# A change to a kernel

A Trainium2 kernel in raw Bass. Each change is traced through the code before it is run; then its result is given, and at the end why.

## The inputs

From the reference program:

~~~python
D_MODEL = 1024
BATCH = 1
SEQ = 512
DEPTH = 1
MIX_WIDTH = D_MODEL
GMLP_WIDTH = MIX_WIDTH // 2
RWKV_WIDTH = MIX_WIDTH - GMLP_WIDTH
HEAD_DIM = 64
GMLP_HEADS = GMLP_WIDTH // HEAD_DIM
RWKV_HEADS = RWKV_WIDTH // HEAD_DIM
CHUNK = 128
DECAY_LORA = 32
ICLR_LORA = 32
GATE_LORA = 96
RWKV_PROJ = 3 * RWKV_WIDTH + DECAY_LORA + ICLR_LORA + GATE_LORA
IN_WIDTH = 2 * GMLP_WIDTH + RWKV_PROJ
N_GROUPS = 4
EXPERTS_PER_GROUP = 8
N_EXPERTS = N_GROUPS * EXPERTS_PER_GROUP
TOP_K = 2
EXPERT_HIDDEN = 512
MOE_BLOCK = 128
RMS_EPS = 1e-6
LN_EPS = 1e-5
GN_EPS = 64e-5
DEPTH_2 = 2
PLE_DIM = 256
N_EVEN = (DEPTH_2 + 1) // 2
N_ODD = DEPTH_2 // 2
SSD_HEADS = 16
SSD_HEAD_DIM = 64
SSD_INNER = SSD_HEADS * SSD_HEAD_DIM
SSD_GROUPS = 2
SSD_HPG = SSD_HEADS // SSD_GROUPS
SSD_STATE = 128
SSD_CONV = 4
SSD_CHUNK = 128
SSD_XBC = SSD_INNER + 2 * SSD_GROUPS * SSD_STATE
SC_DIM = 1024
SC_CONV = 3
MIX_IN = SSD_INNER + SSD_XBC + SSD_HEADS + 3 * SC_DIM
MIX_OUT = SSD_INNER + SC_DIM
def setup_inputs(seed=0):
    out = dict(first_inputs(seed))
    for name, value in second_inputs(seed + 1).items():
        if name != "x":
            out[name + "_2"] = value
    return out
def setup_inputs(seed=0):
    import zlib
    import numpy as np
    out = dict(_drawn_inputs(seed))
    spreads = {}
    factors = {'ada_b': 4.974,
     'norm1_g': 3.462,
     'gmlp_ln_w': 7.621,
     'gmlp_ln_b': 29.05,
     'gmlp_bs': 3.46,
     'rwkv_w2': 6.962,
     'rwkv_a0': 2.727,
     'rwkv_k_k': 26.138,
     'rwkv_k_a': 5.449,
     'rwkv_gn_w': 27.071,
     'rwkv_gn_b': 46.335,
     'norm2_g': 3.524,
     'router_group_b': 8.0,
     'router_expert_b': 22.628,
     'ssd_conv_b_2': 8.0,
     'ssd_d_2': 4.399,
     'ssd_norm_w_2': 29.595,
     'b_qkv_2': 8.0,
     'attn_sinks_2': 8.0,
     'b_o_2': 5.052,
     'b_ple_gate_2': 8.0}
    for name, (base, spread) in spreads.items():
        noise = np.random.default_rng([zlib.crc32(name.encode()), seed]).standard_normal(out[name].shape)
        drawn = base * np.exp(spread * noise) if base else spread * noise
        out[name] = jnp.asarray(drawn.astype(out[name].dtype))
    for name, factor in factors.items():
        out[name] = (out[name] * factor).astype(out[name].dtype)
    return out
~~~

## The kernel

This version passes the check below. Parts that the changes do not touch are left out, as marked.

~~~python
from contextlib import ExitStack
import numpy as np
import concourse.bass as bass
from concourse import mybir
ALU = mybir.AluOpType
ACT = mybir.ActivationFunctionType
AX = mybir.AxisListType
F32 = mybir.dt.float32
I32 = mybir.dt.int32
F32R = mybir.dt.float32r
P = 128
SEQ = 512
D = 1024
KT = D // P
NCH = SEQ // P
HD = 64
LEVELS = 7
RAW = 4
RING = 8
UNIT = 2048
N_EXP = 32
# ... lines 22 to 29 left out
FT = FF // P
# ... lines 31 to 98 left out
def dense_plan():
    plan = []
    def unit(group, nk, nc, fill):
# ... lines 102 to 109 left out
    for name, lo in (("zu", 0), ("r", 1024), ("k", 1536), ("v", 2048)):
        for j in range(2):
            mat((name, j), "w_in", 0, cols(lo + 256 * j, lo + 256 * j + 256))
    mat(("lora_wa",), "w_in", 0, cols(2560, 2624))
    mat(("lora_g",), "w_in", 0, cols(2624, 2720))
    for j in range(8, 24):
        mat(("ada", j), "ada_w", 0, cols(256 * j, 256 * j + 256))
# ... lines 117 to 132 left out
    def ffn(layer):
        for half in range(2):
            for j in GATE_TILES[half]:
                unit(("gu", layer, j), KT, 256, lambda a, j=j: np.concatenate(
                    [rows(a["w_ffn_gate_2"][layer], 0, 8, cols(P * j, P * j + P)),
                     rows(a["w_ffn_up_2"][layer], 0, 8, cols(P * j, P * j + P))], 2))
            for j in range(4):
                for k0, nk in HALF_UNITS[half]:
                    mat(("down", layer, half, j), "w_ffn_down_2", layer, cols(256 * j, 256 * j + 256), k0, nk)
# ... lines 142 to 150 left out
    for j in range(4):
        unit(("wo", j), KT, 256, lambda a, j=j: rows(
# ... lines 153 to 155 left out
PLAN, N_FIRST = dense_plan()
MOE_UNITS = 6 * N_EXP
SPLIT_UNITS = [i for i, p in enumerate(PLAN) if p[0][0] not in ("ada",)]
SPLIT_NO = {i: n for n, i in enumerate(SPLIT_UNITS)}
UNITS_OF = {}
for _i, (_g, _nk, _nc, _) in enumerate(PLAN):
    UNITS_OF.setdefault(_g, []).append((_i, _nk, _nc))
GROUPS = [g for g in dict.fromkeys(p[0] for p in PLAN) if g[0] not in ("ada", "zv")]
# ... lines 164 to 183 stand in the diff
    a += [("comb", m, h) for m in range(4) for h in range(2)] + [("ss", 3)]
    a += [("da_t",), ("last",)]
    a += [("bct", c) for c in range(4)] + [("xst", c, h) for c in range(4) for h in range(2)]
    a += [("cb", g) for g in range(2)]
    a += [("stt", c, g) for c in range(3) for g in range(2)]
    a += [("acs", 0), ("acs", 1)]
# ... lines 190 to 201 left out
AUX = aux_plan()
AUX_NO = {name: i for i, name in enumerate(AUX)}
assert len(AUX_NO) == len(AUX)
# ... lines 205 to 213 left out
PART_NO = {name: i for i, name in enumerate(act_split_plan())}
# ... lines 215 to 223 left out
        self.eng, self.sem, self.n = eng, sem, 0
# ... lines 225 to 228 left out
def last_unit(group):
    return UNITS_OF[group][-1][0]
def build(nc, x_t, params, w_dense, p_t, moe_gate, moe_up, moe_down, out_t, stop=None):
    ctx = ExitStack()
    with ctx:
        at_byte = [SBUF_AT]
        def sb(name, cols_):
            at = at_byte[0]
            at_byte[0] += -(-cols_ * 4 // 32) * 32
            return nc.alloc_sbuf_tensor_at(name, [P, cols_], F32, offset=at)
        sem = Named(nc, ctx)
# ... lines 240 to 244 left out
        mod = sb("mod", 48)
# ... lines 246 to 250 left out
        psA = ctx.enter_context(nc.psum_tensor("psA", [P, 4, 512], F32))
        ident, ones, blk = (masks[:, P * i:P * i + P] for i in range(3))
        strict_u = masks[:, 3 * P:4 * P]
        pair = masks[:, 3 * P:5 * P].rearrange("p (a t) -> p a t", a=2)
        level = [masks[:, (5 + i) * P:(6 + i) * P] for i in range(LEVELS)]
        def pc(name, j=None, n=1):
            lo, w = PCOL[name]
            return par[:, lo:lo + w] if j is None else par[:, lo + j:lo + j + n]
        def flat(lo, n):
            return arena[:, lo:lo + n]
# ... lines 261 to 266 left out
        RF, KF, VF, KKF, AF, CF, EF = (flat(o + 2048 * i, 2048) for i in range(7))
        LO = area(o + 14336, 3)
        sp = o + 14336 + 1536
        BTK, KTK, VTK, UU, SAS = (flat(sp + 512 * i, 512) for i in range(5))
        ST, T2 = flat(sp + 2560, 512), flat(sp + 3072, 512)
        VTOK = area(sp + 2816, 4)
        T1 = area(sp + 1536, 1)
        small = flat(sp + 4864, 512)
        AR = HF.rearrange("p (j c a t) -> p j c a t", j=4, c=4, a=2)
        def ring_of(u, nk, nco):
            lo = (u % RAW) * UNIT
            return ring[:, lo:lo + nk * nco].rearrange("p (k n) -> p k n", k=nk)
        def bank(name):
            return psA[:, AUX_NO[name] % 4, :]
        def dbank(group):
            return psD[:, GROUP_NO[group] % 2, :, :]
        def ready(eng, name):
            eng.wait_ge(sem("aux_ready"), AUX_NO[name] + 1)
        def freed(name):
            return sem(f"aux_free{AUX_NO[name] % 4}")
        def group_ready(eng, group):
            eng.wait_ge(sem("units_done"), last_unit(("zv",) if group[0] == "zv" else group) + 1)
        def group_freed(group):
            return sem(f"pair_free{GROUP_NO[group] % 2}")
        def loaded(eng, u):
            eng.wait_ge(sem(f"ring_full{u % RAW}"), 16 * (u // RAW + 1))
        def parts_of(u, nk, nco):
            lo = 2 * (SPLIT_NO[u] % 2) * UNIT
            return [ring_r[:, lo + UNIT * i:lo + UNIT * i + nk * nco].rearrange("p (k n) -> p k n", k=nk)
                    for i in range(2)]
        def area_r(lo, tiles):
            if (lo, tiles) not in rounded:
                rounded[lo, tiles] = nc.alloc_sbuf_tensor_at(f"rounded{lo}_{tiles}", [P, tiles * SEQ], F32R,
                                                             offset=arena_at + 4 * lo)
            return rounded[lo, tiles][:, :].rearrange("p (k t) -> p k t", k=tiles)
        def parts(hi, lo, tiles):
            return area_r(hi, tiles), area_r(lo, tiles)
# ... lines 304 to 313 left out
                self(last_unit(("zv",) if group[0] == "zv" else group) + 2)
        def part_ready(eng, name, k):
            eng.wait_ge(sem("x_lo"), PART_NO[(name, k)] + 1)
        def part_hi_ready(eng, name, k):
            eng.wait_ge(sem("x_hi"), PART_NO[(name, k)] + 1)
        g1_at, g2_at = ((RAW + 2 * (SPLIT_NO[last_unit((g,))] % 2)) * UNIT for g in ("lora_g", "lora_wa"))
# ... lines 320 to 326 stand in the diff
        AB = RF.rearrange("p (h a t) -> p h a t", h=8, a=2)
        AK = KKF.rearrange("p (h a t) -> p h a t", h=8, a=2)
        BLOCKS = N_EXP + MAX_OVER
        X0_P = parts(14336, 27648, 8)
        row_token = nc.dram_tensor("row_token", (BLOCKS * CAP, 1), F32, kind="Internal").ap()
        token_rows = nc.dram_tensor("token_rows", (SEQ, D), F32, kind="Internal").ap()
# ... lines 333 to 339 left out
        HT = flat(MB, 4096).rearrange("p (m d) -> p m d", m=4)
        msmall = flat(MB + 4096, 2560)
        at = [0]
        def take_small(n, *shape):
            lo = at[0]
            at[0] += n
            v = msmall[:, lo:lo + n]
# ... lines 347 to 362 left out
        XG = [flat(MB + 6656 + 1024 * i, 1024) for i in range(2)]
        XO = flat(MB + 8704, 1024)
        SG, HB, HO = (flat(MB + 10752 + 512 * i, 512) for i in range(3))
# ... lines 366 to 369 left out
        YS = [flat(MB + 12288 + 1024 * i, 1024) for i in range(2)]
        YG = [flat(MB + 14336 + 1024 * i, 1024) for i in range(4)]
# ... lines 372 to 393 left out
        def moe_sync(sp_):
            sp_.wait_ge(sem("units_done"), N_FIRST)
            with sp_.Fori(0, N_EXP // 4) as i:
                for s in range(4):
                    for j in range(6):
# ... lines 399 to 401 left out
                        dst, src = expert_unit(bass.ds(i * 4 + s, 1), j, slot_tile(v % RAW))
                        sp_.dma_start(dst, src).then_inc(sem(f"m_full{v % RAW}"), 16)
            for j in range(PARTS):
                sp_.wait_ge(sem("m_lo"), MOE_UNITS + j + 1)
                dst, src = expert_unit(slice(N_EXP - 1, N_EXP), j, slot_tile(j % RAW))
                sp_.dma_start(dst, src).then_inc(sem(f"m_full{j % RAW}"), 16)
# ... lines 408 to 411 left out
            with sp_.If(n_over > 0):
                for b in range(MAX_OVER):
                    ex = sp_.value_load(over_i[0:1, b:b + 1], min_val=0, max_val=N_EXP - 1)
                    for j in range(6):
                        dst, src = expert_unit(bass.ds(ex, 1), j, slot_tile(j))
                        sp_.dma_start(dst, src).then_inc(sem("o_weights"), 16)
                    sp_.wait_ge(sem("o_stored"), (b + 1) * 16)
        def moe_pool(pool, step):
# ... lines 420 to 446 left out
            for e in range(2, N_EXP + 2):
                buf = e % 2
                pool.wait_ge(sem("xt_ready"), e - 1)
                pool.indirect_dma_start(XG[buf], None, token_rows,
                                        bass.IndirectOffsetOnAxis(ap=idx[:, e:e + 1], axis=0))\
                    .then_inc(sem(f"xg_in{buf}"), 16)
# ... lines 453 to 472 left out
        def moe_act(act, step, root, ahead, x_hi):
# ... lines 474 to 480 left out
            for b in range(2):
                act.dma_start(spare[b:b + 1, :], ident[0:1, :]).then_inc(sem(f"y_stored{b}"), 16)
# ... lines 483 to 486 left out
            for m in range(4):
                for h in range(2):
                    n_ = ("ht", m, h)
                    ready(act, n_)
                    act.activation(HT[:, m, 512 * h:512 * h + 512], bank(n_), ACT.Copy).then_inc(freed(n_), 1)
                    act.wait_ge(freed(n_), AUX_NO[n_] // 4 + 1)
                act.dma_start(token_rows[P * m:P * m + P, :], HT[:, m, :]).then_inc(sem("rows_out"), 16)
            def x_copy(count, buf):
                act.wait_ge(sem("xt_ready"), count)
                act.activation(XEP[buf][0], x_banks, ACT.Copy).then_inc(sem("xe_hi"), 1)
            def m_cut(i, v):
                act.wait_ge(sem(f"m_full{v % RAW}"), (i * 6 + (v // RAW + 1)) * 16)
                act.wait_ge(sem("m_used"), i * 24 + (v + 1))
                act.activation(expert_parts(v)[0], slot_tile(v % RAW), ACT.Copy).then_inc(sem("m_hi"), 1)
            act.wait_ge(sem("idx_ready"), 1)
            act.wait_ge(sem("units_done"), N_FIRST)
# ... lines 503 to 507 left out
            with act.Fori(0, N_EXP // 4) as i:
                for s in range(4):
# ... lines 510 to 518 left out
                    act.activation(HTP[0][:, 0, :], h_bank, ACT.Copy).then_inc(sem("ht_hi"), 1)
# ... lines 520 to 523 left out
                    act.activation(YS[s % 2], y_banks, ACT.Copy).then_inc(sem("y_copied"), 1)
# ... lines 525 to 532 left out
            with act.If(n_over > 0):
                with act.Fori(0, MAX_OVER) as b:
                    act.wait_ge(sem("o_xt"), b + 1)
                    act.activation(XO, x_banks, ACT.Copy).then_inc(sem("o_xe"), 1)
# ... lines 537 to 539 left out
                    act.activation(YS[0], y_banks, ACT.Copy).then_inc(sem("o_ys"), 1)
# ... lines 541 to 553 left out
        def moe_vector(dve, step, take, inv_sqrt, ahead, x_lo):
# ... lines 555 to 558 left out
            take(("ss", 2), dve.tensor_scalar(small[:, :], bank(("ss", 2)), 1.0 / D, 1e-6, ALU.mult, ALU.add))
# ... lines 560 to 629 left out
            dve.tensor_copy(idx, bank(ix)[:, 0:BLOCKS]).then_inc(freed(ix), 1)
            dve.wait_ge(freed(ix), AUX_NO[ix] // 4 + 1)
# ... lines 632 to 636 left out
            def x_rest(count, buf):
                dve.wait_ge(sem("xe_hi"), count)
                dve.tensor_tensor(XEP[buf][1], x_banks, XEP[buf][0], ALU.subtract).then_inc(sem("xe_lo"), 1)
# ... lines 640 to 687 left out
            take(("ss", 3), dve.tensor_scalar(small[:, :], bank(("ss", 3)), 1.0 / D, 1e-6, ALU.mult, ALU.add))
# ... lines 689 to 698 left out
        def moe_tensor(pe, aux, filled, dense, colsum, product):
# ... lines 700 to 752 left out
            for n in range(4):
                pe.wait_ge(sem(f"aux_free{n}"), (AUX_NO[("idx",)] - n) // 4 + 1)
# ... lines 755 to 873 left out
        def second_act(act, step, root, ahead, x_hi):
            for j in range(8):
# ... lines 876 to 880 left out
                act.activation(GB[j % 2], dbank(g)[:, 0, :], ACT.Copy).then_inc(sem("sc_c"), 1)
                ahead.leave(g)
            for q in range(12):
# ... lines 884 to 887 left out
                dst = YS2[:, q, :] if q < 8 else BC[:, q - 8, :]
                act.activation(dst, dbank(g)[:, b, :], ACT.Identity, scale=pc("conv_w", 36 + q),
                               bias=pc("conv_b", q)).then_inc(sem("conv_a"), 1)
                act.wait_ge(sem("conv_b"), q + 1)
                act.activation(dst, dst, ACT.Silu).then_inc(sem("xbc_done"), 1)
# ... lines 893 to 897 left out
            act.activation(gain[0:16, 56:57], pc("a_log")[0:16], ACT.Exp).then_inc(sem("a_exp"), 1)
            for c in range(4):
                n_ = ("bct", c)
                ready(act, n_)
                act.activation(BTOK[:, c].rearrange("p g n -> p (g n)"), bank(n_)[:, 0:256], ACT.Copy)\
                   .then_inc(freed(n_), 1)
# ... lines 904 to 906 left out
            for h in range(16):
# ... lines 908 to 912 left out
                act.activation(CE[h % 4], bank(n_), ACT.Exp).then_inc(freed(n_), 1)
# ... lines 914 to 952 left out
            for layer in range(2):
                if layer == 1:
                    ahead.leave(("vv",))
                    for i in range(N_ATT + 4):
# ... lines 957 to 965 left out
                        if 2 <= i < N_ATT + 2:
# ... lines 967 to 972 left out
                            act.activation(PTB[k % 2][:, 0:2 * w], bank(n_)[:, 0:2 * w], ACT.Copy)\
                               .then_inc(freed(n_), 1)
                        if 3 <= i < N_ATT + 3:
# ... lines 976 to 979 left out
                            act.activation(OA[:, j, P * n:P * n + P], bank(n_)[:, 0:P], ACT.Copy)\
                               .then_inc(freed(n_), 1)
                    n_ = ("pv", N_ATT - 1)
                    act.wait_ge(freed(n_), AUX_NO[n_] // 4 + 1)
# ... lines 984 to 1036 left out
        def second_vector(dve, step, take, inv_sqrt, ahead, x_lo):
# ... lines 1038 to 1063 left out
            for q in range(12):
                g, b = ("xbc", q // 2), q % 2
                dst = YS2[:, q, :] if q < 8 else BC[:, q - 8, :]
# ... lines 1067 to 1100 left out
            last = acs.rearrange("h (c t) -> h c t", c=4)[:, :, P - 1]
# ... lines 1102 to 1155 left out
            for h in range(16):
# ... lines 1157 to 1166 left out
                dve.wait_ge(freed(n_), AUX_NO[n_] // 4 + 1)
# ... lines 1168 to 1201 left out
            def layer_norm(n):
# ... lines 1203 to 1209 left out
                dve.nop().then_inc(freed(m_), 1)
# ... lines 1211 to 1349 left out
        def second_tensor(pe, aux, filled, dense, colsum, weights, product, tile_of):
# ... lines 1351 to 1384 left out
            for c in range(4):
                n_ = ("bct", c)
                pe.wait_ge(freed(n_), AUX_NO[n_] // 4 + 1)
# ... lines 1388 to 1397 left out
            for j in range(8):
# ... lines 1399 to 1404 left out
                for o_ in range(2):
                    h = 2 * j + o_
                    for c in range(4):
                        cs = slice(P * c, P * c + P)
                        dst = out[HD * o_:HD * o_ + HD, cs]
# ... lines 1410 to 1419 left out
            for j in range(4):
                dense(("mix_out", j), lambda k: (YS_HI[k], YS_LO[:, k, :]),
                      at="ys" if j == 0 else None, order=lambda k: (k + 8) % 16)
# ... lines 1423 to 1435 left out
            for layer in range(2):
                if layer == 1:
# ... lines 1438 to 1443 left out
                    u, nk, nco = UNITS_OF[g][0]
# ... lines 1445 to 1450 left out
                    mm.then_inc(sem("units_done"), 1)
                    pe.wait_ge(sem("qkv"), 1)
                    for i in range(N_ATT + 3):
# ... lines 1454 to 1467 left out
                        if i >= 3:
# ... lines 1469 to 1473 left out
                            pe.wait_ge(freed(n_), AUX_NO[n_] // 4 + 1)
# ... lines 1475 to 1483 left out
                    pe.wait_ge(freed(n_), AUX_NO[n_] // 4 + 1)
# ... lines 1485 to 1487 left out
                for half in range(2):
                    for j in GATE_TILES[half]:
                        dense(("gu", layer, j), xr, at=("gu", layer) if j == 0 else None)
                    for j in range(4):
                        dense(("down", layer, half, j),
                              lambda k: (HID_P[0][:, k % HS, :], HID_P[1][:, k % HS, :]),
                              at=("hid", layer) if j == 0 else None, order=lambda k, half=half: FT // 2 * half + k)
# ... lines 1495 to 1505 left out
        def _(sp_):
            sp_.dma_start(XF, x_t).then_inc(sem("x_in"), 16)
            sp_.dma_start(par[:, :], params).then_inc(sem("par_in"), 16)
            def load(i):
                _, nk, nco, _ = PLAN[i]
                if i >= RAW:
                    if i - RAW in SPLIT_NO:
                        sp_.wait_ge(sem("w_lo"), SPLIT_NO[i - RAW] + 1)
                    else:
                        sp_.wait_ge(sem("units_done"), i - RAW + 1)
                lo = (i % RAW) * UNIT
                sp_.dma_start(ring[:, lo:lo + nk * nco], w_dense[i, :, 0:nk * nco])\
                   .then_inc(sem(f"ring_full{i % RAW}"), 16)
            for i in range(N_FIRST):
                load(i)
                if PLAN[i][0] == ("lora_g",):
                    for n, g in ((1, "lora_wa"), (0, "lora_g")):
                        at = g1_at if n == 0 else g2_at
                        sp_.wait_ge(sem("units_done"), last_unit((g,)) + 1)
                        sp_.dma_start(ring[:, at:at + UNIT], w_dense[len(PLAN) + n]).then_inc(sem(f"gm{n + 1}_in"), 16)
# ... lines 1526 to 1535 left out
        def _(pool):
# ... lines 1537 to 1543 left out
            step(pool.affine_select(out=ident, in_=ident, compare_op=ALU.is_equal, fill=0.0, base=0,
# ... lines 1545 to 1549 left out
            for i, m in enumerate(level):
# ... lines 1551 to 1570 left out
        def _(act):
# ... lines 1572 to 1577 left out
            def cut(n):
                u = SPLIT_UNITS[n]
                _, nk, nco, _ = PLAN[u]
                loaded(act, u)
                if n >= 2:
                    act.wait_ge(sem("units_done"), SPLIT_UNITS[n - 2] + 1)
                act.activation(parts_of(u, nk, nco)[0], ring_of(u, nk, nco), ACT.Copy).then_inc(sem("w_hi"), 1)
            ahead = Ahead(cut)
            ahead.limit = last_unit(("lora_g",))
            def x_hi(dst, src, **kw):
                act.activation(dst, src, ACT.Identity if kw else ACT.Copy, **kw).then_inc(sem("x_hi"), 1)
            act.wait_ge(sem("x_in"), 16)
# ... lines 1590 to 1595 stand in the diff
                act.activation(H[:, k, :], H[:, k, :], ACT.Identity, scale=gain[:, k:k + 1],
                               bias=mod[:, k:k + 1]).then_inc(sem("h1"), 1)
                act.wait_ge(sem("h1"), k + 1)
                x_hi(H_P[0][:, k, :], H[:, k, :])
            for h in range(2):
                ahead.enter(("zv", h))
# ... lines 1602 to 1611 left out
            root(small[:, 48:52])
            act.wait_ge(sem("omm"), 1)
            n = 0
            for name, buf in (("r", R), ("k", K), ("v", V)):
                for h in range(2):
                    ahead.enter((name, h))
                    group_ready(act, (name, h))
                    for b in range(2):
                        j = 2 * h + b
                        act.activation(buf[:, j, :], dbank((name, h))[:, b, :], ACT.Identity,
# ... lines 1622 to 1636 left out
            for j in range(4):
                ready(act, ("wl", j))
                act.activation(C[:, j, :], bank(("wl", j)), ACT.Sigmoid, bias=pc("w0", j))\
                   .then_inc(freed(("wl", j)), 1)
            for j in range(4):
                ready(act, ("al", j))
                act.activation(A[:, j, :], bank(("al", j)), ACT.Sigmoid, bias=pc("a0", j))\
                   .then_inc(freed(("al", j)), 1)
# ... lines 1645 to 1650 left out
            for k_, name in ((0, "exp_r"), (1, "exp_a"), (2, "exp_b")):
# ... lines 1652 to 1655 left out
                elif k_ == 1:
                    act.activation(CF, CF, ACT.Exp).then_inc(sem(name), 1)
                else:
                    act.activation(EF, EF, ACT.Exp, scale=-1.0).then_inc(sem(name), 1)
            for c in range(NCH):
                for nm, buf in (("bt", BTK), ("kt", KTK), ("vt", VTK)):
                    ready(act, (nm, c))
                    if c > 0:
                        ready(act, ("st", c - 1))
                    act.activation(buf, bank((nm, c)), ACT.Copy).then_inc(freed((nm, c)), 1)
                for lv in range(LEVELS):
                    for q in range(2):
# ... lines 1668 to 1673 stand in the diff
                act.activation(SAS, bank(("sa", c)), ACT.Copy).then_inc(freed(("sa", c)), 1)
                ready(act, ("y", c))
                act.activation(V[:, :, P * c:P * c + P],
                               bank(("y", c)).rearrange("p (j t) -> p j t", j=4), ACT.Copy)\
                   .then_inc(freed(("y", c)), 1)
            for j in range(4):
# ... lines 1680 to 1697 left out
        def _(dve):
# ... lines 1699 to 1705 left out
            def take(name, ins):
                ins.then_inc(freed(name), 1)
                dve.wait_ge(freed(name), AUX_NO[name] // 4 + 1)
            def cut(n):
                u = SPLIT_UNITS[n]
                _, nk, nco, _ = PLAN[u]
                hi, lo_ = parts_of(u, nk, nco)
                dve.wait_ge(sem("w_hi"), n + 1)
                dve.tensor_tensor(lo_, ring_of(u, nk, nco), hi, ALU.subtract).then_inc(sem("w_lo"), 1)
# ... lines 1715 to 1720 left out
            lo = PCOL["mu_r"][0]
            dve.tensor_scalar(gain[:, 8:23], par[:, lo:lo + 15], -1.0, 1.0, ALU.mult, ALU.add)\
               .then_inc(sem("omm"), 1)
            step(dve.tensor_scalar(gain[:, 24:28], pc("k_a"), -1.0, 1.0, ALU.mult, ALU.add))
            ready(dve, ("ss", 1))
            take(("ss", 1), dve.tensor_scalar(small[:, :], bank(("ss", 1)), 1.0 / D, 1e-6, ALU.mult, ALU.add))
            inv_sqrt(dve.nop(), small[:, :])
            ready(dve, ("mod",))
            take(("mod",), dve.tensor_tensor(mod[:, 0:16], bank(("mod",))[:, 0:16], pc("ada_b", 0, 16), ALU.add))
            step(dve.scalar_tensor_tensor(gain[:, 0:8], mod[:, 8:16], 1.0, pc("norm1_g"), ALU.add, ALU.mult))
            for k in range(KT):
                dve.tensor_tensor(H[:, k, :], X[:, k, :], small[:, :], ALU.mult).then_inc(sem("xn1"), 1)
# ... lines 1733 to 1749 left out
            for name, buf in (("r", R), ("k", K), ("v", V)):
                for h in range(2):
                    ahead.enter((name, h))
                    for b in range(2):
                        j = 2 * h + b
                        dve.wait_ge(sem("shift_a"), n + 1)
                        ins = dve.scalar_tensor_tensor(
# ... lines 1757 to 1784 left out
            for j in range(4):
                dve.wait_ge(freed(("al", j)), AUX_NO[("al", j)] // 4 + 1)
# ... lines 1787 to 1800 left out
            for j in range(4):
                ready(dve, ("bon", j))
                take(("bon", j), dve.tensor_tensor(YC[:, 4 + j, :], bank(("bon", j)), V[:, j, :], ALU.mult))
            step(dve.tensor_scalar(CF, CF, -float(np.exp(-0.5)), None, ALU.mult))
# ... lines 1805 to 1807 left out
            half = small[:, 64:80]
# ... lines 1809 to 1814 left out
            step(dve.tensor_tensor(cum, cum, half.unsqueeze(2).to_broadcast([P, 16, P]), ALU.subtract))
            dve.nop().then_inc(sem("cum"), 1)
            step(dve.tensor_tensor(CF, EF, CF, ALU.subtract))
# ... lines 1818 to 1837 left out
            for c in range(4):
# ... lines 1839 to 1842 left out
                take(n_, dve.tensor_tensor(t1, bank(n_).rearrange("p (j t) -> p j t", j=4), bs, ALU.add))
                step(dve.tensor_tensor(YC[:, 0:4, P * c:P * c + P], YC[:, 0:4, P * c:P * c + P], t1, ALU.mult))
            dve.nop().then_inc(sem("ya"), 1)
            for c in range(NCH):
                for q in range(4):
                    for nm, buf in (("ab", AB), ("ak", AK)):
                        pass
                for nm, buf in (("ab", AB), ("ak", AK)):
                    for q in range(4):
                        n_ = (nm, c, q)
                        ready(dve, n_)
                        if c > 0:
                            ready(dve, ("y", c - 1))
                        take(n_, dve.tensor_tensor(
# ... lines 1857 to 1897 stand in the diff
                    fac = gain[:, 32:48].rearrange("p (j c) -> p j c", c=4)[:, :, c:c + 1]\
                        .to_broadcast([P, 4, P])
                    stv = ST.rearrange("p (j v) -> p j v", j=4)
                    t1v = T2[:, :].rearrange("p (j v) -> p j v", j=4)
                    psv = bank(n_).rearrange("p (j v) -> p j v", j=4)
                    blkb = blk.unsqueeze(1).to_broadcast([P, 4, P])
                    dve.wait_ge(sem("chunk_gain"), 1)
                    take(n_, dve.tensor_tensor(t1v, psv, blkb, ALU.mult))
# ... lines 1906 to 1909 left out
            for c in range(NCH):
                dve.wait_ge(freed(("y", c)), AUX_NO[("y", c)] // 4 + 1)
            for j in range(4):
                n_ = ("gnm", j)
                ready(dve, n_)
                take(n_, dve.scalar_tensor_tensor(E[:, j, :], bank(n_), -1.0 / HD, V[:, j, :], ALU.mult, ALU.add))
                dve.nop().then_inc(sem("gn_c"), 1)
            for j in range(4):
                n_ = ("gnv", j)
                ready(dve, n_)
                take(n_, dve.tensor_scalar(T1[:, 0, :], bank(n_), 1.0 / HD, 64e-5, ALU.mult, ALU.add))
                inv_sqrt(dve.nop(), T1[:, 0, :])
                step(dve.tensor_tensor(E[:, j, :], E[:, j, :], T1[:, 0, :], ALU.mult))
                step(dve.tensor_scalar(E[:, j, :], E[:, j, :], pc("gn_w", j), pc("gn_b", j), ALU.mult, ALU.add))
                step(dve.tensor_tensor(YC[:, 4 + j, :], YC[:, 4 + j, :], E[:, j, :], ALU.add))
            for j in range(4):
                n_ = ("gg", j)
                ready(dve, n_)
                take(n_, dve.tensor_tensor(YC[:, 4 + j, :], YC[:, 4 + j, :], bank(n_), ALU.mult))
# ... lines 1929 to 1933 left out
            for h in range(4):
                ahead.enter(("w_out", h))
                group_ready(dve, ("w_out", h))
                for b in range(2):
                    j = 2 * h + b
                    step(dve.scalar_tensor_tensor(X[:, j, :], dbank(("w_out", h))[:, b, :], mod[:, 16 + j:17 + j],
# ... lines 1940 to 1944 left out
            moe_vector(dve, step, take, inv_sqrt, ahead, x_lo)
            if stop == 2:
                return
            second_vector(dve, step, take, inv_sqrt, ahead, x_lo)
        @block.tensor
        def _(pe):
            done_aux = [0]
            def aux(name):
                n = done_aux[0]
                assert AUX[n] == name, (AUX[n], name)
                done_aux[0] += 1
                if n >= 4:
                    pe.wait_ge(sem(f"aux_free{n % 4}"), n // 4)
                return psA[:, n % 4, :]
            def filled(mm):
                mm.then_inc(sem("aux_ready"), 1)
            def weights(u, nk, nco):
                pe.wait_ge(sem("w_lo"), SPLIT_NO[u] + 1)
                return parts_of(u, nk, nco)
            def product(out, w, x, start, stop_):
                for i, (a, b) in enumerate(((1, 0), (0, 1), (0, 0))):
                    mm = pe.matmul(out, w[a], x[b], start=start and i == 0, stop=stop_ and i == 2)
                return mm
            def dense(group, rhs, widths=(P, P), at=None, order=lambda k: k):
# ... lines 1969 to 1971 left out
                units = UNITS_OF[group]
                k0, total = 0, sum(nk for _, nk, _ in units)
                for u, nk, nco in units:
                    w = weights(u, nk, nco)
                    off = 0
                    for b, width in enumerate(widths):
                        for k in range(nk):
                            if b == 0 and at is not None:
                                part_ready(pe, at, order(k0 + k))
# ... lines 1981 to 1983 left out
                    mm.then_inc(sem("units_done"), 1)
                    k0 += nk
            def tile_of(both):
                return lambda k: (both[0][:, k, :], both[1][:, k, :])
            def colsum(name, src, tiles, m=ones):
                out = aux(name)
# ... lines 1990 to 2012 stand in the diff
                    for k in range(nk):
                        kk_ = 4 * i + k
                        if m == 0:
                            part_ready(pe, "h1", kk_)
                        mm = product(psD[:, m // 2, m % 2, :], [v[:, kk_, P * m:P * m + P] for v in H_P],
                                     [v[:, k, :] for v in w], kk_ == 0, kk_ == KT - 1)
                mm.then_inc(sem("units_done"), 1)
# ... lines 2020 to 2047 left out
            for c in range(NCH):
                tk = slice(P * c, P * c + P)
                for nm, src in (("bt", A), ("kt", K), ("vt", V)):
                    out = aux((nm, c))
                    for j in range(4):
                        mm = pe.transpose(out[:, P * j:P * j + P], src[:, j, tk], ident)
                    filled(mm)
                pe.wait_ge(sem("ar"), 8)
                for nm, src in (("ab", A), ("ak", K)):
                    for q in range(4):
                        out = aux((nm, c, q))
                        hp = slice(HD * (q % 2), HD * (q % 2) + HD)
                        for i in range(2):
                            j = 2 * (q // 2) + i
# ... lines 2062 to 2070 stand in the diff
                    pe.wait_ge(sem("lm"), LEVELS * c + lv + 1)
                    for q in range(2):
                        out = aux(("u", c, lv, q))
# ... lines 2074 to 2101 stand in the diff
                out = aux(("u0", c))
                for h in range(8):
                    j = h // 2
                    if c > 0 and h % 2 == 0:
                        pe.matmul(out[:, P * j:P * j + P], AR[:, j, c, 0, :], ST[:, P * j:P * j + P],
                                  start=True, stop=False, skip_group_check=True)
# ... lines 2108 to 2111 left out
                pe.wait_ge(freed(("u0", c)), AUX_NO[("u0", c)] // 4 + 1)
                for h in range(8):
                    mm = pe.matmul(out[:, HD * h:HD * h + HD], hs(XT, h), UU[:, HD * h:HD * h + HD],
# ... lines 2115 to 2117 left out
                pe.wait_ge(freed(("sa", c)), AUX_NO[("sa", c)] // 4 + 1)
                for h in range(8):
                    j, hp = h // 2, slice(HD * (h % 2), HD * (h % 2) + HD)
# ... lines 2121 to 2123 left out
                    pe.matmul(o_, SAS[:, HD * h:HD * h + HD], AB[:, h, 1, :], start=(c == 0), stop=False)
                    mm = pe.matmul(o_, VTK[:, HD * h:HD * h + HD], AK[:, h, 1, :], start=False, stop=True)
                filled(mm)
                if c < NCH - 1:
                    out = aux(("st", c))
                    for j in range(4):
                        ts_ = slice(P * j, P * j + P)
# ... lines 2131 to 2133 left out
            for c in range(NCH):
                pe.wait_ge(freed(("y", c)), AUX_NO[("y", c)] // 4 + 1)
# ... lines 2136 to 2144 left out
            for h in range(4):
                dense(("w_out", h), tile_of(YC_P), at="yc" if h == 0 else None)
# ... lines 2147 to 2159 left out
    for i, (_, nk, nco, fill) in enumerate(PLAN):
# ... lines 2161 to 2178 left out
~~~

## The check

Each version is built for the chip and then run in the instruction-level simulator with its race detector on. The run must end, and the outputs must be finite and agree with the reference within bounds. A version can fail by a data race, a semaphore race, a deadlock, NaN or inf, wrong values, a read of memory that it has not written, or a refusal by the build. The simulator fills memory that was never written with NaN and refuses most reads of bytes that still belong to an earlier tile. The race detector takes semaphore waits and drains, with what follows from them, as order. Queue order serves between TensorE's matmuls and transposes, except in the row-tile case below; on another engine it does not order a compute instruction's write after an earlier compute instruction's read, whatever the distance. It also counts as data races, when nothing orders them, two engines on one PSUM bank and 32-partition quadrant, reads included; two matmuls from different row tiles of one tiling mode into one bank and quadrant; and two Pool instructions in which different Q7 cores both read or both write the same 16 partitions, the cores being counted from each operand's start partition. A wait on an engine's compute instruction covers its earlier compute instructions. Most reads of SBUF or PSUM bytes last written under another tensor's name are refused, padding included.

## Change 1, to the kernel above

~~~diff
--- before.py
+++ after.py
@@ -164,20 +164,24 @@
 GROUPS = [("zv", 0), ("zv", 1)] + GROUPS
 GROUP_NO = {g: i for i, g in enumerate(GROUPS)}
 def aux_plan():
-    a = [("ss", 1), ("mod",)]
+    a = [("ss", 1)] + [("mr", 0, j) for j in range(8)] + [("mod",)]
     a += [("wl", j) for j in range(4)] + [("al", j) for j in range(4)]
     a += [("kn", j) for j in range(4)] + [("bon", j) for j in range(4)]
     a += [("gm", c) for c in range(4)]
     for c in range(NCH):
         a += [("bt", c), ("kt", c), ("vt", c)]
         a += [("ab", c, q) for q in range(4)] + [("ak", c, q) for q in range(4)]
-        a += [("mo", c)]
         for lv in range(LEVELS):
             a += [("u", c, lv, q) for q in range(2)]
+            if 1 <= lv <= 4:
+                a += [("mr", c + 1, lv - 1)]
             if lv > 0:
-                if lv < LEVELS - 1:
-                    a += [("xn", c, lv, q) for q in range(2)]
-                a += [("xt", c, lv, q) for q in range(2)]
+                for q in range(2):
+                    if lv < LEVELS - 1:
+                        a += [("xn", c, lv, q)]
+                    a += [("xt", c, lv, q)]
+                if lv in (2, 4):
+                    a += [("mo", c, lv // 2 - 1)]
         a += [("u0", c), ("sa", c), ("y", c)] + ([("st", c)] if c < NCH - 1 else [])
     a += [("gnm", j) for j in range(4)] + [("gnv", j) for j in range(4)] + [("gg", j) for j in range(4)]
     a += [("ss", 2), ("lg",), ("rank",)] + [("ht", m, h) for m in range(4) for h in range(2)] + [("idx",)]
@@ -320,7 +324,9 @@
         G1, G2 = ring[:, g1_at:g1_at + UNIT], ring[:, g2_at:g2_at + UNIT].rearrange("p (k n) -> p k n", k=4)
         LORAS = [(("lora_wa",), 0, 32, 0), (("lora_wa",), 1, 32, 1), (("lora_g",), 0, 96, 2)]
         VTMP = flat(sp + 2816, 2048)
-        LM, UI = CF[:, 0:1024], CF[:, 1024:2048]
+        LM = [CF[:, 0:1024], flat(o + 14336, 1024)]
+        UI = CF[:, 1024:2048]
+        MROW0, MROW = flat(sp, 2048), small
         H_P = parts(o + 3 * 2048, o + 5 * 2048, 8)
         YC_P = parts(o, o + 4 * 2048, 8)
         XI, XT = EF[:, 0:1024], EF[:, 1024:2048]
@@ -1590,6 +1596,13 @@
             act.activation(YF, XF, ACT.Square).then_inc(sem("sq1"), 1)
             act.wait_ge(sem("par_in"), 16)
             root(small[:, :])
+            def mod_row(c, j, at, dst):
+                n_ = ("mr", c, j)
+                ready(act, n_)
+                act.activation(dst[0:1, 256 * at:256 * at + 256], bank(n_)[0:1, 0:256], ACT.Copy)\
+                   .then_inc(freed(n_), 1)
+            for j in range(8):
+                mod_row(0, j, j, MROW0)
             ahead(last_unit(("zv",)))
             for k in range(KT):
                 act.wait_ge(sem("xn1"), k + 1)
@@ -1668,6 +1681,11 @@
                         ready(act, ("u", c, lv, q))
                         act.activation(UI[:, 512 * q:512 * q + 512], bank(("u", c, lv, q)), ACT.Copy)\
                            .then_inc(freed(("u", c, lv, q)), 1)
+                    if 1 <= lv <= 4:
+                        n = lv - 1
+                        if lv == 3:
+                            ready(act, ("mo", c, 0))
+                        mod_row(c + 1, n, n % 2, MROW)
                 ready(act, ("u0", c))
                 act.activation(UU, bank(("u0", c)), ACT.Copy).then_inc(freed(("u0", c)), 1)
                 ready(act, ("sa", c))
@@ -1857,41 +1875,45 @@
                             buf[:, 4 * (q // 2) + q % 2:4 * (q // 2) + q % 2 + 3:2], bank(n_).rearrange("p (h a t) -> p h a t", h=2, a=2),
                             pair.unsqueeze(1).to_broadcast([P, 2, 2, P]), ALU.mult))
                 idb = ident.unsqueeze(1).to_broadcast([P, 8, P])
-                lmv, xiv, xtv = (t.rearrange("p (h t) -> p h t", h=8) for t in (LM, XI, XT))
+                xiv, xtv = (t.rearrange("p (h t) -> p h t", h=8) for t in (XI, XT))
+                lmv = [t.rearrange("p (h t) -> p h t", h=8) for t in LM]
+                def level_part(lv):
+                    if lv >= 2:
+                        ready(dve, ("u", c, lv - 2, 1))
+                    dve.tensor_tensor(lmv[lv % 2], AB[:, :, 0, :], level[lv].unsqueeze(1).to_broadcast([P, 8, P]),
+                                      ALU.mult).then_inc(sem("lm"), 1)
+                level_part(0)
+                level_part(1)
                 for lv in range(LEVELS):
-                    if lv == 1:
-                        n_ = ("mo", c)
-                        ready(dve, n_)
-                        lo = 16 + 8 * c
-                        take(n_, dve.tensor_tensor(mod[:, lo:lo + 8], bank(n_)[:, 0:8], pc("ada_b", lo, 8), ALU.add))
-                    if lv > 0:
-                        ready(dve, ("u", c, lv - 1, 1))
-                    step(dve.tensor_tensor(lmv, AB[:, :, 0, :], level[lv].unsqueeze(1).to_broadcast([P, 8, P]),
-                                           ALU.mult))
-                    dve.nop().then_inc(sem("lm"), 1)
                     if lv == 0:
-                        step(dve.tensor_tensor(xtv, lmv, idb, ALU.add))
+                        dve.wait_ge(sem("lm"), LEVELS * c + 1)
+                        step(dve.tensor_tensor(xtv, lmv[0], idb, ALU.add))
                         for q in range(2):
                             n_ = ("u", c, lv, q)
                             ready(dve, n_)
                             dve.wait_ge(freed(n_), AUX_NO[n_] // 4 + 1)
                             qs = slice(4 * q, 4 * q + 4)
-                            step(dve.tensor_tensor(xiv[:, qs], UI.rearrange("p (h t) -> p h t", h=8)[:, qs],
-                                                   idb[:, qs], ALU.add))
-                            dve.nop().then_inc(sem("x_new"), 1)
+                            dve.tensor_tensor(xiv[:, qs], UI.rearrange("p (h t) -> p h t", h=8)[:, qs],
+                                              idb[:, qs], ALU.add).then_inc(sem("x_new"), 1)
                         continue
-                    if lv < LEVELS - 1:
-                        for q in range(2):
-                            n_ = ("xn", c, lv, q)
+                    if lv + 1 < LEVELS:
+                        level_part(lv + 1)
+                    for q in range(2):
+                        qs = slice(512 * q, 512 * q + 512)
+                        for nm, buf in (("xn", XI), ("xt", XT))[lv == LEVELS - 1:]:
+                            n_ = (nm, c, lv, q)
                             ready(dve, n_)
-                            take(n_, dve.tensor_tensor(XI[:, 512 * q:512 * q + 512], XI[:, 512 * q:512 * q + 512],
-                                                       bank(n_), ALU.add))
-                    for q in range(2):
-                        n_ = ("xt", c, lv, q)
+                            if nm == "xn" or lv == LEVELS - 1:
+                                dve.wait_ge(sem("x_new"), 2 * (LEVELS * c + lv - 1) + q + 1)
+                            dve.tensor_tensor(buf[:, qs], buf[:, qs], bank(n_), ALU.add).then_inc(freed(n_), 1)
+                        dve.wait_ge(freed(n_), AUX_NO[n_] // 4 + 1)
+                        dve.nop().then_inc(sem("x_new"), 1)
+                    if lv in (2, 4):
+                        n_ = ("mo", c, lv // 2 - 1)
                         ready(dve, n_)
-                        take(n_, dve.tensor_tensor(XT[:, 512 * q:512 * q + 512], XT[:, 512 * q:512 * q + 512],
-                                                   bank(n_), ALU.add))
-                        dve.nop().then_inc(sem("x_new"), 1)
+                        lo = 16 + 8 * c + 4 * (lv // 2 - 1)
+                        dve.tensor_tensor(mod[:, lo:lo + 4], bank(n_)[:, 0:4], pc("ada_b", lo, 4), ALU.add)\
+                           .then_inc(freed(n_), 1)
                 if c < NCH - 1:
                     n_ = ("st", c)
                     ready(dve, n_)
@@ -1990,23 +2012,28 @@
                 for k in range(tiles):
                     mm = pe.matmul(out, m, src(k), start=(k == 0), stop=(k == tiles - 1))
                 filled(mm)
-            def modulation(out, units):
-                for n, j in enumerate(units):
-                    u, nk, nco = UNITS_OF[("ada", j)][0]
-                    loaded(pe, u)
-                    w = ring_of(u, nk, nco)
-                    for b in range(2):
-                        for k in range(KT):
-                            mm = pe.matmul(out[:, 2 * n + b:2 * n + b + 1], w[:, k, P * b:P * b + P],
-                                           pc("c", k), start=(k == 0), stop=(k == KT - 1))
-                    mm.then_inc(sem("units_done"), 1)
+            def modulation(c, j, unit):
+                out = aux(("mr", c, j))
+                u, nk, nco = UNITS_OF[("ada", unit)][0]
+                loaded(pe, u)
+                w = ring_of(u, nk, nco)
+                for k in range(KT):
+                    mm = pe.matmul(out[0:1, 0:256], pc("c", k), w[:, k, :], start=(k == 0), stop=(k == KT - 1))
+                mm.then_inc(sem("units_done"), 1)
+                filled(pe.matmul(out[0:1, 256:257], pc("c", 0), pc("c", 0), start=True, stop=True))
+            def to_column(name, row, n, last):
+                out = aux(name)
+                pe.wait_ge(freed(last), AUX_NO[last] // 4 + 1)
+                for i in range(n):
+                    mm = pe.matmul(out[:, i:i + 1], row[0:1, P * i:P * i + P], ones[0:1, 0:1], start=True, stop=True)
+                filled(mm)
             pe.wait_ge(sem("consts"), 1)
             pe.wait_ge(sem("sq1"), 1)
             colsum(("ss", 1), lambda k: YC[:, k, :], KT)
             pe.wait_ge(sem("par_in"), 16)
-            out = aux(("mod",))
-            modulation(out, range(8))
-            pe.matmul(out[:, 16:17], ident, pc("c", 0), start=True, stop=True).then_inc(sem("aux_ready"), 1)
+            for j in range(8):
+                modulation(0, j, j)
+            to_column(("mod",), MROW0, 16, ("mr", 0, 7))
             for i, (u, nk, nco) in enumerate(UNITS_OF[("zv",)]):
                 w = weights(u, nk, nco)
                 for m in range(4):
@@ -2062,9 +2089,6 @@
                             mm = pe.matmul(out[:, 256 * i:256 * i + 256], src[hp, j, tk],
                                            AR[hp, j, c, :, :].rearrange("p a t -> p (a t)"), start=True, stop=True)
                         filled(mm)
-                out = aux(("mo", c))
-                modulation(out, range(8 + 4 * c, 12 + 4 * c))
-                filled(pe.matmul(out[:, 8:9], ident, pc("c", 0), start=True, stop=True))
                 def hs(t, h):
                     return t[:, P * h:P * h + P]
                 for lv in range(LEVELS):
@@ -2074,28 +2098,30 @@
                         if lv > 0:
                             pe.wait_ge(sem("x_new"), 2 * (LEVELS * c + lv - 1) + q + 1)
                         for i in range(4):
-                            mm = pe.matmul(out[:, P * i:P * i + P], hs(LM, 4 * q + i),
+                            mm = pe.matmul(out[:, P * i:P * i + P], hs(LM[lv % 2], 4 * q + i),
                                            ident if lv == 0 else hs(XI, 4 * q + i), start=True, stop=True)
                         filled(mm)
+                    if 1 <= lv <= 4:
+                        modulation(c + 1, lv - 1, 7 + 4 * c + lv)
                     if lv == 0:
                         continue
-                    if lv < LEVELS - 1:
-                        for q in range(2):
-                            n_ = ("u", c, lv, q)
+                    for q in range(2):
+                        n_ = ("u", c, lv, q)
+                        if lv < LEVELS - 1:
                             out = aux(("xn", c, lv, q))
                             pe.wait_ge(freed(n_), AUX_NO[n_] // 4 + 1)
                             for i in range(4):
                                 mm = pe.matmul(out[:, P * i:P * i + P], hs(XT, 4 * q + i), hs(UI, 4 * q + i),
                                                start=True, stop=True)
                             filled(mm)
-                    for q in range(2):
-                        n_ = ("u", c, lv, q)
                         out = aux(("xt", c, lv, q))
                         pe.wait_ge(freed(n_), AUX_NO[n_] // 4 + 1)
                         for i in range(4):
                             mm = pe.matmul(out[:, P * i:P * i + P], hs(UI, 4 * q + i), hs(XT, 4 * q + i),
                                            start=True, stop=True)
                         filled(mm)
+                    if lv in (2, 4):
+                        to_column(("mo", c, lv // 2 - 1), MROW, 4, ("mr", c + 1, lv - 1))
                 pe.wait_ge(sem("x_new"), 2 * LEVELS * (c + 1))
                 if c > 0:
                     pe.wait_ge(sem("state"), c)
~~~

### Trace

1. Hunks in order.
 - aux_plan: eight ("mr",0,j) before ("mod",). Per chunk, ("mo",c) goes; ("mr",c+1,0..3) enter at lv 1..4, xn/xt interleave by q, and ("mo",c,0/1) follow lv 2 and 4.
 - Buffers: LM becomes two buffers, CF[:,0:1024] and arena o+14336..o+15360. MROW0 is sp..sp+2048 and MROW is `small`.
 - ACT: mod_row copies, eight at the start and four per chunk.
 - DVE: level_part runs one level ahead; several `step`/`take` waits are replaced by waits on lm, x_new and freed.
 - PE: modulation yields a row on partition 0, to_column turns it into columns, and the xn/xt order changes.

2. Does PE call `aux` in plan order? Start: ss1=0, mr=1..8, mod=9; the code emits colsum, eight modulation, to_column. At lv 0 it emits only u,u and then `continue`. At lv 2 it emits u0,u1,mr(c+1,1),xn0,xt0,xn1,xt1,mo(c,0), the plan's order. At lv 5 there is no mr and no mo. At lv 6 it emits u0,u1,xt0,xt1. The `AUX[n] == name` assertion holds.

3. Does each slot get exactly one free? u and mr are freed by ACT; xn, xt and mo by DVE. The growth is 8 + 5*4 = 28 slots, a multiple of 4, so every later name keeps its bank. The MoE wait `(AUX_NO[("idx",)] - n) // 4 + 1` is computed from the number and follows it.

4. Start-up. mr(0,3)=4 needs aux_free0>=1, from DVE's take of ss1. mr(0,4)=5 needs aux_free1>=1, from ACT's mr(0,0). ACT runs `root(small[:, :])` first, which depends on DVE's ss1 work, and DVE only later waits for mod. No cycle. to_column waits on mr(0,7)=8: aux_free0>=3, whose increments are ss1, mr(0,3), mr(0,7). All eight copies precede that increment on ACT. DVE's mod waits aux_free1>=3 from slots 1,5,9. Closed.

5. Is the arithmetic right? lhsT = pc("c",k) [128,1] and rhs = w[:,k,:] [128,256] give [1,256], accumulated over eight k in one bank. to_column has K=1, M=128, N=1, so column i holds row[128i+p]. Unit 7+4c+lv gives 8..11 for c=0, 12..15 for c=1 and 20..23 for c=3. Destination lo is 16,20 for c=0 and 40,44 for c=3, ending at 48, mod's width. The extra product at column 256 lies outside the read 0:256; by the Trainium skill on PSUM, first_mm clears bits and not data, and the row is already finished, so it survives.

6. Are the operands legal? All are fp32 in SBUF, output is in PSUM, partition start is 0, and `ones` is covered by PE's wait on consts. ACT reads one partition from PSUM and writes SBUF. The K=1 products use one row position and go to a bank already freed by its previous user, so no other row tile writes there.

7. Can MROW be overwritten before PE reads it? Chunk 0: mr(1,0) fills 0:256, mr(1,1) fills 256:512, and mo(0,0) waits for the latter. At lv 3 ACT runs `ready(act, ("mo", c, 0))` before writing 0:256 again; the lv 4 write is behind the same wait. mo(0,1) waits mr(1,3). In chunk 1 the first write comes after ACT's ready on u0 of chunk 0, a later PE slot than mo(0,1), and matmuls complete in order by the Trainium skill on TensorE. Last chunk alike. Earlier readers of `small` precede lm through DVE's waits and the PE chain.

8. Is MROW0 live against something else? It overlaps BTK, KTK, VTK, UU and T1. While it is filled, DVE stands at ready(mod), and BTK is first filled in chunk 0, long after PE read the row. Both use the arena name.

9. Is LM[1] over live data? It covers LO tiles 0 and 1, while LORAS puts the gate input in tile 2, at o+15360..15872, which gg needs later. Tiles 0 and 1 feed wl and al, whose banks DVE saw freed. H_P ends at o+14336. No loss.

10. LM reuse. Part 2 waits u(c,0,1), the last PE reader of LM[0]; part 3 waits u(c,1,1) for LM[1]; part 6 waits u(c,4,1). DVE's own read in xtv completed by `step`, and lm>=7c+1 precedes it. Parts 0 and 1 of a new chunk follow DVE's ready on y(c-1), past all u. PE asks lm>=7c+lv+1 and gets seven increments per chunk. DVE's rewriting of AB in the next chunk is behind the same y wait, so part 6's read of AB is ordered.

11. Removed steps on XI and XT. lv 0 increments x_new at 14c+1 and 14c+2. At lv 1 q 0, DVE waits 14c+1 before updating XI; XT was covered by step. Could the nop increment overtake q 1's tensor increment? ready(xn,c,1,0) implies PE passed u(c,1,1), which needed 14c+2. At later levels xt's freed wait precedes the nop and covers xn too. At lv 6 only xt runs, and it waits 14c+11+q, count 2*(7c+5)+q+1. The final count is 14(c+1), matching PE.

12. Interleaving hazards. xt(c,lv,0) is filled after both PE reads of XT half 0, so DVE may write it then; xn half 0 is read only by the earlier u. For half 1, DVE writes only half 0 before PE's xn1 reads half 1. ACT's next UI half comes after PE's xn/xt of that half. DVE's lv 0 reads of UI are ordered through x_new and u(c,1,q).

13. mod's new write has no immediate wait. Its free is waited by PE four slots later, and DVE later waits on PE slots past that, so the w_out read of mod is ordered.

14. Cycle search in a level: ACT needs u,u,mr; PE's xn0 needs u0 freed; DVE's level_part needs u of the previous level; mo needs mr freed, which xt1's bank already required. Ada units are consumed in increasing order, so the ring loads advance.

15. Forecast: it should pass. The riskiest access is ACT's rewrite of MROW[0:256] at lv 3, closed by `ready(act, ("mo", c, 0))`; next is LM[1] over LO, closed by tile 2 holding the gate. The contents of the omitted lines around `small` and LO remain the residual risk.

Verdict before the run: it passes the check (chance of passing: 87 in 100).

### Result

The version passed the check.

## Why change 1 passed

A near version failed with a data race:

~~~text
PsumBankConflict: PSUM bank conflict (core 0): Activation READ(psA) and the earlier PE WRITE(psA) both use PSUM bank 5, partitions 0-31, and nothing orders them: the earlier instruction is PE instruction #17 and engine Activation is only synchronized with PE instructions through #16.
Prior Instruction I-7043 :  PE Matmult out=[dt.float32@psA_set+768:[[2048, 1], [1, 1]]] in=[dt.float32@ring_49_set+2047:[[16384, 128], [1, 1]], dt.float32@par_51_set+7:[[919, 128], [1, 1]]] start_tensor_calc=True stop_tensor_calc=True tile_size=(128, 32) tile_position=(0, 0)  update:S[units_done]++1
[cut]
~~~

From that version to this one:

~~~diff
--- before.py
+++ after.py
@@ -2020,7 +2020,6 @@
                 for k in range(KT):
                     mm = pe.matmul(out[0:1, 0:256], pc("c", k), w[:, k, :], start=(k == 0), stop=(k == KT - 1))
-                mm.then_inc(sem("aux_ready"), 1)
-                pe.matmul(out[0:1, 256:257], pc("c", KT - 1), w[:, KT - 1, 255:256], start=True, stop=True)\
-                  .then_inc(sem("units_done"), 1)
+                mm.then_inc(sem("units_done"), 1)
+                filled(pe.matmul(out[0:1, 256:257], pc("c", 0), pc("c", 0), start=True, stop=True))
             def to_column(name, row, n, last):
                 out = aux(name)
~~~

The line most easily got wrong is the last one in `modulation`: `filled(pe.matmul(out[0:1, 256:257], pc("c", 0), pc("c", 0), start=True, stop=True))`. It puts `aux_ready` on the last matmul that touches the bank. `mod_row` does `ready(act, n_)` and then reads the bank, so its wait covers all PE writes there. `units_done` sits on the eighth product, the last to read the ring slot.

The near version put `aux_ready` on that eighth product and then wrote `out[0:1, 256:257]` with only `units_done`. The message fits. `psA_set+768` is 512 + 256: index 1 of `psA`, column 256, the bank of ("mr", 0, 0). The operands at ring offset 2047 and `par` offset 7 match `w[:, KT - 1, 255:256]` and `pc("c", KT - 1)`. Eight `colsum` matmuls and eight modulation products make 16, where Activation's knowledge ends; the unordered write is PE instruction #17. The ACT reader is likely the copy in `mod_row`, since the message gives no id for it.

The columns are disjoint (0 to 255 against 256), but the rule goes by PSUM bank and quadrant. The check's text and the message state it, and the Trainium skill's PSUM page calls such an overlap a hardware error. The near version on a chip: not run.

The trace in hindsight. The forecast was right. The hazard shown by the near run was not tested. Step 5 takes up the extra product at column 256 but asks only whether the row's data survives, not whether ACT may read the bank while that write is in flight. The closing line is `filled(...)` on that product. Recounted and correct: 28 added slots, `lm` seven per chunk, `x_new` 14 per chunk, units 8 to 23, `mod` columns 16 to 48. Steps 4, 7 and 9 rest partly on omitted lines (`root`, `inv_sqrt`, other uses of `small`, the readers of `LO`). The pass settles step 15's doubt about `small` and `LO` for the simulator only.

To carry over. When an extra matmul is added to a PSUM bank and quadrant that another engine will read, check that the read is ordered after the last matmul there, for example by a wait on a semaphore that this matmul or a later one increments, even if the extra one writes a column nobody reads.
